# A change to a kernel

A Trainium2 kernel in raw Bass. Each change is traced through the code before it is run; then its result is given, and at the end why.

## The inputs

From the reference program:

~~~python
D_MODEL = 1024
BATCH = 1
SEQ = 256
DEPTH = 2
HEAD_DIM = 64
N_HEADS = D_MODEL // HEAD_DIM
MIX_WIDTH = N_HEADS * HEAD_DIM
H_FOX = 5
H_MOBA = 5
H_DIL = N_HEADS - H_FOX - H_MOBA
ROT_DIM = HEAD_DIM // 4
ROPE_THETA = 500000.0
Q_BLOCK = 128
FORGET_BIAS_INIT = 3.0
MOBA_BLOCK = 256
MOBA_TOPK = 3
MOBA_Q_CHUNK = 16
DIL_PATTERNS = ((128, 1), (512, 4), (2048, 16))
BAND_BLOCK = 128
D_FF = 3584
N_EXPERTS = 8
TOP_K = 2
MOE_ROW_BLOCK = 256
EPS = 1e-6
kernel_name = "hymba_fox_moba_dilated_moe"
_drawn_inputs = setup_inputs
def setup_inputs(seed: int = 0) -> dict:
    key = jax.random.key(seed)
    ks = iter(jax.random.split(key, 64))
    def nrm(shape, scale):
        return jax.random.normal(next(ks), shape, jnp.float32) * scale
    def gain(n):
        return 1.0 + nrm((n,), 0.02)
    inp = {"x": nrm((BATCH, SEQ, D_MODEL), 1.0)}
    for l in range(DEPTH):
        p = "l%d_" % l
        inp[p + "norm_mix"] = gain(D_MODEL)
        inp[p + "w_in"] = nrm((D_MODEL, 3 * MIX_WIDTH + H_FOX), D_MODEL ** -0.5)
        inp[p + "b_f"] = FORGET_BIAS_INIT + nrm((H_FOX,), 0.5)
        inp[p + "mix_gain"] = gain(MIX_WIDTH)
        inp[p + "w_out"] = nrm((MIX_WIDTH, D_MODEL), MIX_WIDTH ** -0.5)
        inp[p + "norm_ffn"] = gain(D_MODEL)
        if l % 2 == 0:
            inp[p + "w1"] = nrm((D_MODEL, D_FF), D_MODEL ** -0.5)
            inp[p + "w3"] = nrm((D_MODEL, D_FF), D_MODEL ** -0.5)
            inp[p + "w2"] = nrm((D_FF, D_MODEL), D_FF ** -0.5)
        else:
            inp[p + "w_router"] = nrm((D_MODEL, N_EXPERTS), D_MODEL ** -0.5)
            inp[p + "we1"] = nrm((N_EXPERTS, D_MODEL, D_FF), D_MODEL ** -0.5)
            inp[p + "we3"] = nrm((N_EXPERTS, D_MODEL, D_FF), D_MODEL ** -0.5)
            inp[p + "we2"] = nrm((N_EXPERTS, D_FF, D_MODEL), D_FF ** -0.5)
    inp["final_norm"] = gain(D_MODEL)
    return inp
def setup_inputs(seed=0):
    import zlib
    import numpy as np
    out = dict(_drawn_inputs(seed))
    spreads = {}
    factors = {'l1_norm_mix': 2.827, 'l1_norm_ffn': 2.845, 'final_norm': 2.986}
    for name, (base, spread) in spreads.items():
        noise = np.random.default_rng([zlib.crc32(name.encode()), seed]).standard_normal(out[name].shape)
        drawn = base * np.exp(spread * noise) if base else spread * noise
        out[name] = __import__('jax').numpy.asarray(drawn.astype(out[name].dtype))
    for name, factor in factors.items():
        out[name] = (out[name] * factor).astype(out[name].dtype)
    return out
~~~

## The kernel

This version passes the check below. Parts that the changes do not touch are left out, as marked.

~~~python
import concourse.bass as bass
from concourse import mybir
from contextlib import ExitStack
F32 = mybir.dt.float32
F32R = mybir.dt.float32r
I32 = mybir.dt.int32
U32 = mybir.dt.uint32
ALU = mybir.AluOpType
ACT = mybir.ActivationFunctionType
AX = mybir.AxisListType.X
P = 128
D = 1024
S = 256
HD = 64
NH = 16
H_FOX = 5
H_MOBA = 5
F = 3584
NE = 8
EPS = 1e-6
TT = S // P
KD = D // P
# ... lines 23 to 25 left out
GROUP = WIDE
# ... lines 27 to 36 left out
CAP = P
SCATTER_BANKS = (1, 3, 4, 5)
SCATTER, SPREAD = 3, 21
TRI = 3 * P
GROUPS = ((0, H_FOX * HD), (H_FOX * HD, (H_FOX + H_MOBA) * HD), ((H_FOX + H_MOBA) * HD, D))
C_ID, C_LT, C_ONE, C_IOTA = 0, 128, 256, 384
C_CAUSAL, C_UNION, C_MULT = 512, 512 + TRI, 512 + 2 * TRI
C_COS = 512 + 3 * TRI
C_SIN = C_COS + TT * HALF
C_SEL = C_SIN + TT * HALF
C_END = C_SEL + H_FOX * P
# ... lines 48 to 54 stand in the diff
         16: [("scores", 6), ("probs", 5), ("values", 4)], 17: [("scores", 7), ("probs", 6), ("values", 5)],
         18: [("turn", 2), ("probs", 7), ("values", 6)], 19: [("scores", 8), ("values", 7)],
         20: [("scores", 9), ("probs", 8)], 21: [("scores", 10), ("probs", 9), ("values", 8)],
         22: [("scores", 11), ("probs", 10), ("values", 9)], 23: [("probs", 11), ("values", 10)],
# ... lines 59 to 70 left out
        for half in range(2):
# ... lines 72 to 75 left out
def hybrid_trunk(nc, a, out):
    ctx = ExitStack()
    with ctx:
        def sb(name, shape, dt=F32):
            return ctx.enter_context(nc.sbuf_tensor(name, shape, dt))
        def sem(name):
            return ctx.enter_context(nc.semaphore(name))
# ... lines 83 to 88 left out
        hT_hi = sb("hT_hi", [P, KD, S], F32R)
        hT_lo = sb("hT_lo", [P, KD, S], F32R)
        gain = sb("gain", [P, D])
        work = sb("work", [P, TT * 3 * D + 2 * KD * S])
        hid = sb("hid", [P, TT, GROUP])
# ... lines 94 to 97 left out
        bf = sb("b_forget", [H_FOX, 1])
        wr = sb("w_router", [P, KD, NE])
        rope_t1 = sb("rope_t1", [P, 4 * HB * HALF])
        wf_cut = sb("w_forget_cut", [P, KD, 2, H_FOX], F32R)
        wr_cut = sb("w_router_cut", [P, KD, 2, NE], F32R)
        small = sb("small", [P, 320])
        idx8 = sb("idx8", [P, TT, 8], U32)
        counts = sb("counts", [1, 16], I32)
        ident = const[:, C_ID:C_ID + P]
        before = const[:, C_LT:C_LT + P]
        ones = const[:, C_ONE:C_ONE + P]
# ... lines 109 to 113 left out
        probs = hid[:, :, 0:TRI]
# ... lines 115 to 121 left out
        y_sb = work[:, o:o + D]
        hg_hi = hT_hi[:, :, 0:CAP]
        hg_lo = hT_lo[:, :, 0:CAP]
# ... lines 125 to 130 stand in the diff
        rinv = small[:, 112:144].rearrange("p (t h) -> p t h", t=TT)
        cT = small[:, 144:144 + TT * H_FOX].rearrange("p (t h) -> p t h", t=TT)
        lg = small[:, 160:176].rearrange("p (t e) -> p t e", t=TT)
        top = small[:, 176:192].rearrange("p (t e) -> p t e", t=TT)
# ... lines 135 to 140 left out
        dz = small[:, 288:290]
# ... lines 142 to 147 left out
        fox = early[0:H_FOX, 0:2 * S].rearrange("h (r t) -> h r t", r=2)
        rope_t = (h[:, :, :].rearrange("p t d -> p (t d)")[:, H_FOX * TRI:H_FOX * TRI + 4 * HB * HALF],
                  rope_t1[:, :])
        bank = [ctx.enter_context(nc.psum_tensor(f"bank{i}", [P, 512], F32)) for i in range(8)]
        const_in, x_in, small_in = sem("const_in"), sem("x_in"), sem("small_in")
        wf_in = sem("wf_in")
        gain_in = sem("gain_in")
        tile_in = [sem(f"tile_in{i}") for i in range(RAW_SLOTS)]
# ... lines 156 to 162 stand in the diff
                                                            sem("wr_hi_done"), sem("wr_cut_done"))
        forget_done, forget_ln, c_ready = sem("forget_done"), sem("forget_ln"), sem("c_ready")
        proj_by_act, proj_by_dve = sem("proj_by_act"), sem("proj_by_dve")
        bias_done, bias_ready = sem("bias_done"), sem("bias_ready")
        rope_by_dve, rope_by_pool = sem("rope_by_dve"), sem("rope_by_pool")
        pool_chain = sem("pool_chain")
        qk_tr_done, qkT_by_act, qkT_by_dve = sem("qk_tr_done"), sem("qkT_by_act"), sem("qkT_by_dve")
        scores_done, logits_ready, exp_done, weighted = (sem("scores_done"), sem("logits_ready"),
                                                         sem("exp_done"), sem("weighted"))
        probs_tr_done, probsT_ready, pv_done, o_ready = (sem("probs_tr_done"), sem("probsT_ready"),
                                                         sem("pv_done"), sem("o_ready"))
        silu_done, hid_done = sem("silu_done"), sem("hid_done")
        hid_tr_done, hidT_hi_done, hidT_done = sem("hid_tr_done"), sem("hidT_hi_done"), sem("hidT_done")
        router_done, top_ready, z_ready, mask_ready = (sem("router_done"), sem("top_ready"),
                                                       sem("z_ready"), sem("mask_ready"))
        pos_done, counts_ready = sem("pos_done"), sem("counts_ready")
        pick_ready = sem("pick_ready")
        gather_done, hg_hi_done, hg_ready = sem("gather_done"), sem("hg_hi_done"), sem("hg_ready")
        scatter_done, scatter_added = sem("scatter_done"), sem("scatter_added")
        gated_ready, spread_done, spread_ready = sem("gated_ready"), sem("spread_done"), sem("spread_ready")
        y_copied = sem("y_copied")
        out_ready, out_stored = sem("out_ready"), sem("out_stored")
        act_chain = sem("act_chain")
        dve_chain, dve_chain_pass, dve_chain_end = sem("dve_chain"), sem("dve_chain_pass"), sem("dve_chain_end")
        def linker(eng, s):
            n = [0]
            def link(ins):
                n[0] += 1
                ins.then_inc(s, 1)
                eng.wait_ge(s, n[0])
            return link
        MIX0 = (0, MIX_TILES + PER_FFN)
        FFN0 = (MIX_TILES, 2 * MIX_TILES + PER_FFN)
        silu_before_cut = {2 * (up_tile(g) + 2) + CUT_SLOTS - 1: g for g in range(NG)}
        mult_before_cut = {2 * (up_tile(g) + 4) + CUT_SLOTS - 1: g for g in range(NG)}
        hid_before_cut = {2 * (up_tile(g + 1) + 1 if g + 1 < NG else down_tile(g)) + CUT_SLOTS: g for g in range(NG)}
        def per_trip(trip, step):
            return 0 if isinstance(trip, int) and trip == 0 else trip * step
        def halves(n):
            return (2 * n, 2 * n + 1)
        def raw_half(m):
            n = m // 2
            return raw[:, n % RAW_SLOTS, (m % 2) * HALF_TILE:(m % 2 + 1) * HALF_TILE]
        split_tiles = [n0 + 2 * beta + half for n0 in MIX0 for beta, (kind, _) in enumerate(BLOCKS) if kind == "qk"
# ... lines 207 to 209 left out
        def cut_hi(act, m, trip=0):
# ... lines 211 to 214 left out
            act.copy(w_hi[:, m % CUT_SLOTS, :], raw_half(m)).then_inc(hi_done, 1)
        def cut_lo(dve, m, trip=0):
            dve.wait_ge(hi_done, m + 1 + per_trip(trip, 2 * PER_FFN))
            dve.tensor_tensor(w_lo[:, m % CUT_SLOTS, :], raw_half(m), w_hi[:, m % CUT_SLOTS, :].bitcast(F32),
                              ALU.subtract).then_inc(cut_done, 1)
        def block_out(beta, t):
            kind, b = BLOCKS[beta]
            if kind == "v":
                return qkv[:, t, 2 * D + b * WIDE:2 * D + (b + 1) * WIDE], bank[t][:, :]
            return (qkv[:, t, 0:2 * D].rearrange("p (s n) -> p s n", s=2)[:, :, b * HB * HD:(b + 1) * HB * HD],
                    bank[t][:, :].rearrange("p (s n) -> p s n", s=2))
# ... lines 226 to 244 left out
        def _(sp):
# ... lines 246 to 301 left out
            for t in range(TT):
                sp.wait_ge(out_ready, t + 1)
# ... lines 304 to 306 left out
        def _(pool):
# ... lines 308 to 311 left out
            for i, name in enumerate(order):
# ... lines 313 to 315 left out
                if i in (1, 4):
                    if i == 1:
                        pool.wait_ge(const_in, 16)
                    for beta, (kind, b) in enumerate(BLOCKS):
                        if kind == "qk" and b:
                            pool.wait_ge(proj_by_dve, 6 * (i // 3) + beta + 1)
                            rotate(pool, link, b, 1, rope_by_pool)
        @block.scalar
        def _(act):
            link = linker(act, act_chain)
            def copy_transposed(stage):
                for b in range(4):
# ... lines 328 to 346 stand in the diff
                    act.wait_ge(small_in, 16)
# ... lines 348 to 358 stand in the diff
                        lo, hi = (0, P) if t == 0 else (P, TRI)
                        row = probs[:, hh % 2, lo:hi]
                        ins = act.activation(row, row, ACT.Exp, bias=negmax[:, hh, t:t + 1],
                                             accum_out=rowsum[:, t, hh:hh + 1])
                    ins.then_inc(exp_done, 1)
                def copy_probsT(hh):
# ... lines 365 to 367 left out
                    act.copy(probsT[:, hh % 2, :], bank[4 + hh % 2][:, 0:TRI]).then_inc(probsT_ready, 1)
                for s in range(max(STEPS) + 1):
# ... lines 370 to 377 stand in the diff
                                       ACT.Copy, scale=HD ** -0.5).then_inc(qkT_by_act, 1)
                    for hh in steps(s, "probs"):
# ... lines 380 to 386 stand in the diff
            def silu(g, trip, tokens):
# ... lines 388 to 402 stand in the diff
                if m in silu_before_cut:
# ... lines 404 to 413 stand in the diff
                for half in range(2):
                    act.wait_ge(gather_done, per_trip(trip, 2) + half + 1)
                    act.copy(hg_hi[:, half * 4:half * 4 + 4, :], bank[4 + half][:, :].rearrange("p (k c) -> p k c", k=4)
                             ).then_inc(hg_hi_done, 1)
            def expert(pass_no, e, last):
# ... lines 419 to 429 left out
                for half in range(2):
                    act.copy(y_sb[:, half * 512:(half + 1) * 512], bank[6 + half][:, :]).then_inc(y_copied, 1)
# ... lines 432 to 442 left out
            act.wait_ge(counts_ready, 1)
            most = act.value_load(counts[0:1, NE:NE + 1], min_val=0, max_val=S)
# ... lines 445 to 473 stand in the diff
                    dve.tensor_tensor(hT_lo[:, 2 * b:2 * b + 2, :], bank[4 + b][:, :].rearrange("p (k t) -> p k t", k=2),
# ... lines 475 to 501 stand in the diff
                        for t in range(TT):
                            lo, hi = (0, P) if t == 0 else (P, TRI)
                            link(dve.scalar_tensor_tensor(out=fox_bias[:, hh, lo:hi], in0=src[:, 0:hi - lo],
# ... lines 505 to 507 left out
                def logits(hh):
# ... lines 509 to 511 left out
                    if hh < H_FOX:
                        bias = fox_bias[:, hh, :]
                    else:
                        c0 = C_CAUSAL if hh < H_FOX + H_MOBA else C_UNION
                        bias = const[:, c0:c0 + TRI]
                    for t in range(TT):
                        lo, hi = (0, P) if t == 0 else (P, TRI)
                        ins = dve.tensor_tensor_reduce(out=probs[:, hh % 2, lo:hi], in0=bank[2 + hh % 2][:, lo:hi],
# ... lines 520 to 524 left out
                def weight(hh):
                    dve.wait_ge(exp_done, NH * layer + hh + 1)
                    for t in range(TT):
                        lo, hi = (0, P) if t == 0 else (P, TRI)
                        row = probs[:, hh % 2, lo:hi]
                        ins = dve.tensor_tensor_reduce(out=row, in0=row, in1=const[:, C_MULT + lo:C_MULT + hi],
                                                       scale=1.0, scalar=0.0, op0=ALU.mult, op1=ALU.add,
                                                       accum_out=rowsum[:, t, hh:hh + 1])
                        if t == 0:
                            link(ins)
                    ins.then_inc(weighted, 1)
                def divide(q4):
                    dve.wait_ge(pv_done, NH * layer + 4 * q4 + 4)
                    link(dve.reciprocal(rinv[:, :, 4 * q4:4 * q4 + 4], rowsum[:, :, 4 * q4:4 * q4 + 4]))
                    src = bank[6 + q4 % 2][:, :].rearrange("p (t h d) -> p t h d", t=TT, h=4)
# ... lines 540 to 545 left out
                for s in range(max(STEPS) + 1):
                    for hh in steps(s, "probs"):
# ... lines 548 to 556 left out
                    if s % 4 == 0 and 0 < s <= PROJ_HALVES:
                        kind, b = BLOCKS[s // 4 - 1]
                        if kind == "qk" and b:
                            dve.wait_ge(proj_by_act, 6 * layer + s // 4)
# ... lines 561 to 567 stand in the diff
                                        bank[3][:, :].rearrange("p (c t) -> p c t", c=2)).then_inc(qkT_by_dve, 1)
                    for hh in steps(s, "scores"):
                        logits(hh)
# ... lines 571 to 575 left out
                for t in range(TT):
                    for i, (lo, hi) in enumerate(GROUPS):
                        link(dve.tensor_tensor_reduce(out=h[:, t, lo:hi], in0=o_tok[:, t, lo:hi],
# ... lines 579 to 585 stand in the diff
                        ins = dve.scalar_tensor_tensor(out=h[:, t, lo:hi], in0=o_tok[:, t, lo:hi],
                                                       scalar=rstd[:, 3 * t + i:3 * t + i + 1], in1=gm[:, lo:hi],
                                                       op0=ALU.mult, op1=ALU.mult)
                        if i < 2:
                            link(ins)
                    ins.then_inc(y_ready, 1)
                copy_transposed(3 * layer + 1)
                cut_lo(dve, 2 * n0 + 31)
                for half in range(2):
                    dve.wait_ge(half_used, 2 * (n0 + 12 + 2 * half + 2))
# ... lines 596 to 601 stand in the diff
            def hidden(g, trip, tokens):
                n = FFN0[0 if tokens == TT else 1]
                count = TT * g if tokens == TT else TT * NG + g
# ... lines 605 to 611 stand in the diff
                    dve.tensor_tensor(hidT_lo[:, t, :], bank[2 + t][:, :], hidT_hi[:, t, :].bitcast(F32), ALU.subtract
                                      ).then_inc(hidT_done, 1)
# ... lines 614 to 621 stand in the diff
                if m in mult_before_cut:
                    hidden(mult_before_cut[m], 0, TT)
                cut_lo(dve, 2 * FFN0[0] + m)
            dve.wait_ge(half_used, 2 * (FFN0[0] + PER_FFN))
            for t in range(TT):
# ... lines 627 to 635 stand in the diff
            by_part = bank[4][:, 0:TT * 2 * NE].rearrange("p (t u e) -> p t u e", t=TT, u=2)
            link(dve.tensor_copy(lg, by_part[:, :, 0, :]))
            link(dve.tensor_tensor(lg, lg, by_part[:, :, 1, :], ALU.add))
            for t in range(TT):
# ... lines 640 to 646 stand in the diff
            dve.tensor_tensor(mask, pick0, pick1, ALU.add).then_inc(mask_ready, 1)
            dve.wait_ge(mask_ready, 1)
            dve.wait_ge(z_ready, 1)
# ... lines 650 to 663 left out
            def experts(pass_no, link):
# ... lines 665 to 689 left out
                def expert(e, last):
                    trip = moe_trip(pass_no, e)
                    i = e + (NE + 1) * pass_no
                    for m in range(CUT_SLOTS, 2 * PER_FFN + CUT_SLOTS):
# ... lines 694 to 701 left out
                        if m == 2 * SPREAD - CUT_SLOTS:
                            for t in range(TT):
                                dve.tensor_scalar(
                                    gated[:, t, :], pick[:, bass.ds(e, 1), t, :].rearrange("p e c -> p (e c)"),
                                    gate[:, t, bass.ds(e, 1)], None, ALU.mult).then_inc(gated_ready, 1)
                        if m == 2 * (SPREAD + 1) + CUT_SLOTS:
                            dve.wait_ge(spread_done, trip + 1)
                            dve.tensor_copy(spread, bank[1][:, 0:S]).then_inc(spread_ready, 1)
# ... lines 710 to 717 left out
            dve.wait_ge(scatter_added, 4 * (NE + 1))
            most = dve.value_load(counts[0:1, NE:NE + 1], min_val=0, max_val=S)
            with dve.If(most > CAP):
# ... lines 721 to 727 stand in the diff
                for t in range(TT):
                    pe.wait_ge(ready, value + t + 1)
                    for k in range(KD):
                        c0 = (k % 2) * S + t * P
                        ins = pe.transpose(bank[4 + k // 2][:, c0:c0 + P], h[:, t, k * P:(k + 1) * P], ident)
                        if t == TT - 1 and k % 2 == 1:
                            ins.then_inc(tr_done, 1)
            def await_hT(stage):
                pe.wait_ge(hT_done, 4 * stage + 4)
            def await_cut(m, trip=0):
                pe.wait_ge(cut_done, m + 1 + per_trip(trip, 2 * PER_FFN))
# ... lines 739 to 743 left out
            def half_product(m, kk0, a_hi, a_lo, banks, trip=0):
                await_cut(m, trip)
                for t in range(len(banks)):
                    for k in range(KT // 2):
                        kk = kk0 + k
                        ins = product(banks[t][:, :], a_hi[:, kk, t * P:(t + 1) * P],
                                      a_lo[:, kk, t * P:(t + 1) * P], m, slice(k * WIDE, (k + 1) * WIDE),
                                      kk == 0, kk == KD - 1)
                ins.then_inc(half_used, 1)
# ... lines 753 to 755 left out
            def project(n0, c, banks):
                for half in range(2):
                    d_product(n0 + 2 * c + half, half, hT_hi, hT_lo, banks)
# ... lines 759 to 772 stand in the diff
                        pe.transpose(bank[4][:, t * H_FOX:(t + 1) * H_FOX], fox[:, 0, t * P:(t + 1) * P],
                                     ident[0:H_FOX, 0:H_FOX])
                    for hh in range(H_FOX):
                        ins = pe.matmul(bank[5 + hh // 2][:, (hh % 2) * S:(hh % 2 + 1) * S],
                                        const[0:H_FOX, C_SEL + hh * P:C_SEL + (hh + 1) * P], fox[:, 1, :],
                                        start=True, stop=True)
                    ins.then_inc(bias_done, 1)
                def turn(b):
# ... lines 781 to 784 left out
                    for which in range(2):
                        for cc in range(2):
                            for t in range(TT):
                                c0 = which * D + (2 * b + cc) * P
                                ins = pe.transpose(bank[2 + which][:, cc * S + t * P:cc * S + (t + 1) * P],
                                                   qkv[:, t, c0:c0 + P], ident)
                        ins.then_inc(qk_tr_done, 1)
                def scores(hh):
# ... lines 793 to 802 left out
                def transpose_probs(hh):
# ... lines 804 to 807 left out
                    else:
                        pe.wait_ge(weighted, (NH - H_FOX - H_MOBA) * layer + hh - H_FOX - H_MOBA + 1)
                    if hh >= 2:
                        pe.wait_ge(probsT_ready, NH * layer + hh - 1)
                    for blk in range(3):
                        ins = pe.transpose(bank[4 + hh % 2][:, blk * P:(blk + 1) * P],
                                           probs[:, hh % 2, blk * P:(blk + 1) * P], ident)
                    ins.then_inc(probs_tr_done, 1)
                def values(hh):
# ... lines 817 to 822 left out
                    c0 = (hh % 4) * HD
# ... lines 824 to 828 left out
                for s in range(max(STEPS) + 1):
                    if s % 4 == 0 and 0 < s <= PROJ_HALVES:
# ... lines 831 to 839 stand in the diff
                        elif kind == "scores":
                            scores(i)
                        elif kind == "probs":
# ... lines 843 to 846 left out
                await_hT(3 * layer + 1)
                for half in range(2):
                    project(n0 + 12, half, [bank[2 * half + t] for t in range(TT)])
            def swiglu(n0, trip, tokens, a_hi, a_lo, y_banks, behind):
                count = 0 if tokens == TT else TT * NG
                def transpose_hid(g):
                    for t in range(tokens):
                        pe.wait_ge(hid_done, count + tokens * g + t + 1 + per_trip(trip, NG))
                        for c in range(CH):
                            ins = pe.transpose(bank[2 + t][:, c * P:(c + 1) * P], hid[:, t, c * P:(c + 1) * P], ident)
                        ins.then_inc(hid_tr_done, 1)
                for j, (kind, g, half) in enumerate(ffn_order()):
                    n = n0 + j
                    if kind == "w1" and half == 0 and g:
                        pe.wait_ge(silu_done, count + tokens * g + per_trip(trip, NG))
                    if kind == "w3" and half == 0 and g:
                        pe.wait_ge(hidT_done, count + tokens * g + per_trip(trip, NG))
# ... lines 864 to 888 left out
            await_hT(2)
# ... lines 890 to 892 left out
            await_hT(5)
            pe.wait_ge(wr_cut_done, 1)
            for t in range(TT):
                for k in range(KD):
                    for part in (hT_hi, hT_lo):
                        ins = pe.matmul(bank[4][:, t * 2 * NE:(t + 1) * 2 * NE], part[:, k, t * P:(t + 1) * P],
                                        wr_cut[:, k, :, :].rearrange("p u e -> p (u e)"),
                                        start=(k == 0 and part is hT_hi), stop=(k == KD - 1 and part is hT_lo))
            ins.then_inc(router_done, 1)
            pe.wait_ge(mask_ready, 1)
            pe.matmul(bank[5][:, 0:NE], before, mask[:, 0, :], start=True, stop=True)
            pe.matmul(bank[5][:, NE:2 * NE], ones, mask[:, 0, :], start=True, stop=False)
# ... lines 905 to 910 stand in the diff
                        for t in range(TT):
                            rows = pick[:, bass.ds(e, 1), t, :].rearrange("p e c -> p (e c)")
                            kk = half * 4 + k
                            ins = pe.matmul(bank[4 + half][:, k * CAP:(k + 1) * CAP], h[:, t, kk * P:(kk + 1) * P],
                                            rows, start=(t == 0), stop=(t == TT - 1))
                    ins.then_inc(gather_done, 1)
# ... lines 917 to 923 left out
            def expert(pass_no, e, last):
# ... lines 925 to 927 left out
                def spread_gates():
                    pe.wait_ge(gated_ready, per_trip(trip, 2) + 2)
                    pe.wait_ge(scatter_added, 4 * i + 4)
                    for t in range(TT):
                        ins = pe.transpose(bank[1][:, t * P:(t + 1) * P], gated[:, t, :], ident)
                    ins.then_inc(spread_done, 1)
# ... lines 934 to 995 left out
~~~

## The check

Each version is built for the chip and then run in the instruction-level simulator with its race detector on. The run must end, and the outputs must be finite and agree with the reference within bounds. A version can fail by a data race, a semaphore race, a deadlock, NaN or inf, wrong values, a read of memory that it has not written, or a refusal by the build. The simulator fills memory that was never written with NaN and refuses most reads of bytes that still belong to an earlier tile.

## Change 1, to the kernel above

~~~diff
--- before.py
+++ after.py
@@ -48,7 +48,7 @@
 BLOCKS = (("qk", 0), ("v", 0), ("qk", 1), ("qk", 2), ("v", 1), ("qk", 3))
 PROJ_HALVES = 4 * len(BLOCKS)
 HB = 4
-STEPS = {3: [("bias", 0)], 5: [("turn", 0)], 6: [("scores", 0)], 7: [("scores", 1), ("probs", 0)],
+STEPS = {0: [("forget", 0)], 1: [("turn_forget", 0)], 3: [("bias", 0)], 5: [("turn", 0)], 6: [("scores", 0)], 7: [("scores", 1), ("probs", 0)],
          8: [("scores", 2), ("probs", 1), ("values", 0)], 9: [("scores", 3), ("probs", 2), ("values", 1)],
          10: [("probs", 3), ("values", 2)], 11: [("values", 3)],
          13: [("turn", 1)], 14: [("scores", 4)], 15: [("scores", 5), ("probs", 4)],
@@ -125,6 +125,9 @@
         ss = small[:, 0:8]
         rstd = small[:, 8:16]
         newton = small[:, 306:314]
+        rstd_x = small[:, 314:316]
+        square = hid[:, :, :].rearrange("p t n -> p (t n)")
+        forget_tok = small[:, 256:256 + TT * H_FOX].rearrange("p (t h) -> p t h", t=TT)
         negmax = small[:, 16:48].rearrange("p (h t) -> p h t", t=TT)
         rowmax = small[:, 48:80].rearrange("p (h t) -> p h t", t=TT)
         rowsum = small[:, 80:112].rearrange("p (t h) -> p t h", t=TT)
@@ -156,7 +159,9 @@
         hi_done, cut_done, half_used = sem("hi_done"), sem("cut_done"), sem("half_used")
         h_ready = sem("h_ready")
         y_ready = sem("y_ready")
-        var_ready, root_ready = sem("var_ready"), sem("root_ready")
+        var_ready, root_ready, rstd_ready = sem("var_ready"), sem("root_ready"), sem("rstd_ready")
+        h_scaled = sem("h_scaled")
+        forget_tok_done, forget_tok_ready = sem("forget_tok_done"), sem("forget_tok_ready")
         tr_done = sem("tr_done")
         hT_hi_done, hT_done = sem("hT_hi_done"), sem("hT_done")
         wf_hi_done, wf_cut_done, wr_hi_done, wr_cut_done = (sem("wf_hi_done"), sem("wf_cut_done"),
@@ -328,19 +333,19 @@
                     act.wait_ge(tr_done, 4 * stage + b + 1)
                     act.copy(hT_hi[:, 2 * b:2 * b + 2, :], bank[4 + b][:, :].rearrange("p (k t) -> p k t", k=2)
                              ).then_inc(hT_hi_done, 1)
-            def root(norm_no, n):
+            def root(norm_no, r):
                 act.wait_ge(var_ready, norm_no + 1)
-                link(act.activation(rstd[:, 0:n], ss[:, 0:n], ACT.Ln))
-                act.activation(rstd[:, 0:n], rstd[:, 0:n], ACT.Exp, scale=-0.5).then_inc(root_ready, 1)
+                link(act.activation(r, ss[:, 0:r.shape[1]], ACT.Ln))
+                act.activation(r, r, ACT.Exp, scale=-0.5).then_inc(root_ready, 1)
             def mixer(layer):
                 n0 = MIX0[layer]
                 act.wait_ge(wf_in, 32 * (layer + 1))
                 act.copy(wf_cut[:, :, 0, :], wf[:, :, :]).then_inc(wf_hi_done, 1)
-                root(3 * layer, TT)
                 if not layer:
                     for m in halves(0):
                         cut_hi(act, m)
                 copy_transposed(3 * layer)
+                root(3 * layer, rstd_x)
                 if not layer:
                     for m in halves(1):
                         cut_hi(act, m)
@@ -348,11 +353,12 @@
                     act.copy(wr_cut[:, :, 0, :], wr[:, :, :]).then_inc(wr_hi_done, 1)
                 for s in range(4, CUT_SLOTS):
                     cut_hi(act, 2 * n0 + s)
-                act.wait_ge(forget_done, layer + 1)
-                link(act.activation(fox[:, 0, :], bank[4][0:H_FOX, 0:S], ACT.Identity, bias=bf[:, :]))
-                link(act.activation(fox[:, 1, :], fox[:, 0, :], ACT.Abs))
-                link(act.activation(fox[:, 1, :], fox[:, 1, :], ACT.Exp, scale=-1.0))
-                act.activation(fox[:, 1, :], fox[:, 1, :], ACT.Ln, bias=1.0).then_inc(forget_ln, 1)
+                def forget_logarithm():
+                    act.wait_ge(forget_done, layer + 1)
+                    link(act.activation(fox[:, 0, :], bank[4][0:H_FOX, 0:S], ACT.Identity, bias=bf[:, :]))
+                    link(act.activation(fox[:, 1, :], fox[:, 0, :], ACT.Abs))
+                    link(act.activation(fox[:, 1, :], fox[:, 1, :], ACT.Exp, scale=-1.0))
+                    act.activation(fox[:, 1, :], fox[:, 1, :], ACT.Ln, bias=1.0).then_inc(forget_ln, 1)
                 def exps(hh):
                     act.wait_ge(logits_ready, NH * layer + hh + 1)
                     for t in range(TT):
@@ -370,8 +376,12 @@
                     if s < PROJ_HALVES:
                         if s % 4 == 3:
                             act.wait_ge(half_used, 2 * n0 + s + 1)
-                            act.copy(*block_out(s // 4, 0)).then_inc(proj_by_act, 1)
+                            act.wait_ge(rstd_ready, 3 * layer + 1)
+                            act.activation(*block_out(s // 4, 0), ACT.Copy, scale=rstd_x[:, 0:1]
+                                           ).then_inc(proj_by_act, 1)
                         cut_hi(act, 2 * n0 + s + CUT_SLOTS)
+                    if s == 1:
+                        forget_logarithm()
                     for b in steps(s, "turn"):
                         act.wait_ge(qk_tr_done, 2 * (4 * layer + b) + 1)
                         act.activation(qkT[:, 2 * b:2 * b + 2, :], bank[2][:, :].rearrange("p (c t) -> p c t", c=2),
@@ -380,7 +390,7 @@
                         copy_probsT(hh)
                     for hh in steps(s, "scores"):
                         exps(hh)
-                root(3 * layer + 1, 3 * TT)
+                root(3 * layer + 1, rstd[:, 0:3 * TT])
                 copy_transposed(3 * layer + 1)
                 for m in halves(n0 + 15)[1:] + halves(FFN0[layer]) + halves(FFN0[layer] + 1):
                     cut_hi(act, m)
@@ -388,15 +398,17 @@
                 n = FFN0[0 if tokens == TT else 1]
                 act.wait_ge(half_used, 2 * (n + up_tile(g) + 2) + per_trip(trip, 2 * PER_FFN))
                 for t in range(tokens):
-                    act.activation(hid[:, t, :], bank[t][:, :], ACT.Silu).then_inc(silu_done, 1)
+                    scale = rstd_x[:, t:t + 1] if tokens == TT else 1.0
+                    act.activation(hid[:, t, :], bank[t][:, :], ACT.Silu, scale=scale).then_inc(silu_done, 1)
             def hid_hi(count, trip, tokens):
                 for t in range(tokens):
                     act.wait_ge(hid_tr_done, count + t + 1 + per_trip(trip, NG))
                     act.copy(hidT_hi[:, t, :], bank[2 + t][:, :]).then_inc(hidT_hi_done, 1)
             mixer(0)
             n0 = FFN0[0]
-            root(2, TT)
             copy_transposed(2)
+            root(2, rstd_x)
+            act.wait_ge(rstd_ready, 3)
             for m in range(4, 2 * PER_FFN + 4):
                 if m in hid_before_cut:
                     hid_hi(TT * hid_before_cut[m], 0, TT)
@@ -404,10 +416,13 @@
                     silu(silu_before_cut[m], 0, TT)
                 cut_hi(act, 2 * n0 + m)
             mixer(1)
-            root(5, TT)
             copy_transposed(5)
+            root(5, rstd_x)
             for m in range(4, CUT_SLOTS):
                 cut_hi(act, 2 * FFN0[1] + m)
+            act.wait_ge(rstd_ready, 6)
+            for t in range(TT):
+                act.activation(h[:, t, :], h[:, t, :], ACT.Copy, scale=rstd_x[:, t:t + 1]).then_inc(h_scaled, 1)
             act.wait_ge(top_ready, 1)
             act.activation(z, dz, ACT.Exp).then_inc(z_ready, 1)
             def gathered_hi(trip):
@@ -445,29 +460,43 @@
             with act.If(most > CAP):
                 experts(1)
                 act.nop()
-            root(6, TT)
+            root(6, rstd_x)
         @block.vector
         def _(dve):
             link = linker(dve, dve_chain)
             def await_gain(i):
                 dve.wait_ge(gain_in, 16 * (i + 1))
                 return gain[:, :]
-            def inverse_root(norm_no, n, link):
+            def variance(norm_no, n):
                 dve.tensor_scalar(ss[:, 0:n], ss[:, 0:n], EPS, None, ALU.add).then_inc(var_ready, 1)
+            def inverse_root(norm_no, r, link):
+                n = r.shape[1]
                 dve.wait_ge(root_ready, norm_no + 1)
-                link(dve.tensor_tensor(newton[:, 0:n], rstd[:, 0:n], rstd[:, 0:n], ALU.mult))
+                link(dve.tensor_tensor(newton[:, 0:n], r, r, ALU.mult))
                 link(dve.tensor_tensor(newton[:, 0:n], newton[:, 0:n], ss[:, 0:n], ALU.mult))
                 link(dve.tensor_scalar(newton[:, 0:n], newton[:, 0:n], -0.5, 1.5, ALU.mult, ALU.add))
-                link(dve.tensor_tensor(rstd[:, 0:n], rstd[:, 0:n], newton[:, 0:n], ALU.mult))
-            def norm(gain_no, done, link):
+                dve.tensor_tensor(r, r, newton[:, 0:n], ALU.mult).then_inc(rstd_ready, 1)
+                dve.wait_ge(rstd_ready, norm_no + 1)
+            def sum_squares(t, link):
+                link(dve.tensor_tensor_reduce(out=square, in0=x[:, t, :], in1=x[:, t, :], scale=1.0 / D, scalar=0.0,
+                                              op0=ALU.mult, op1=ALU.add, accum_out=ss[:, t:t + 1]))
+            def gained(gain_no, t):
+                dve.tensor_tensor(h[:, t, :], x[:, t, :], await_gain(gain_no), ALU.mult).then_inc(h_ready, 1)
+            def norm_products(norm_no):
+                sum_squares(0, link)
+                copy_transposed(norm_no)
+                sum_squares(1, link)
+                variance(norm_no, TT)
+                inverse_root(norm_no, rstd_x, link)
+            def final_norm(link):
                 for t in range(TT):
-                    link(dve.tensor_tensor_reduce(out=h[:, t, :], in0=x[:, t, :], in1=x[:, t, :], scale=1.0 / D, scalar=0.0,
-                                                  op0=ALU.mult, op1=ALU.add, accum_out=ss[:, t:t + 1]))
-                inverse_root(gain_no, TT, link)
-                g = await_gain(gain_no)
+                    sum_squares(t, link)
+                variance(6, TT)
+                inverse_root(6, rstd_x, link)
+                g = await_gain(6)
                 for t in range(TT):
-                    dve.scalar_tensor_tensor(out=h[:, t, :], in0=x[:, t, :], scalar=rstd[:, t:t + 1], in1=g,
-                                             op0=ALU.mult, op1=ALU.mult).then_inc(done, 1)
+                    dve.scalar_tensor_tensor(out=h[:, t, :], in0=x[:, t, :], scalar=rstd_x[:, t:t + 1], in1=g,
+                                             op0=ALU.mult, op1=ALU.mult).then_inc(out_ready, 1)
             def copy_transposed(stage):
                 for b in range(4):
                     dve.wait_ge(hT_hi_done, 4 * stage + b + 1)
@@ -475,27 +504,35 @@
                                       hT_hi[:, 2 * b:2 * b + 2, :].bitcast(F32), ALU.subtract).then_inc(hT_done, 1)
             def mixer(layer):
                 n0 = MIX0[layer]
-                norm(3 * layer, h_ready, link)
+                if not layer:
+                    for t in range(TT):
+                        gained(0, t)
+                    norm_products(0)
                 dve.wait_ge(wf_hi_done, layer + 1)
                 dve.tensor_tensor(wf_cut[:, :, 1, :], wf[:, :, :], wf_cut[:, :, 0, :].bitcast(F32), ALU.subtract
                                   ).then_inc(wf_cut_done, 1)
                 if not layer:
-                    for m in halves(0):
-                        cut_lo(dve, m)
-                copy_transposed(3 * layer)
-                if not layer:
-                    for m in halves(1):
+                    for m in halves(0) + halves(1):
                         cut_lo(dve, m)
                     dve.wait_ge(wr_hi_done, 1)
                     dve.tensor_tensor(wr_cut[:, :, 1, :], wr[:, :, :], wr_cut[:, :, 0, :].bitcast(F32), ALU.subtract
                                       ).then_inc(wr_cut_done, 1)
                 for s in range(4, CUT_SLOTS):
                     cut_lo(dve, 2 * n0 + s)
-                dve.wait_ge(forget_ln, layer + 1)
-                link(dve.tensor_scalar(fox[:, 0, :], fox[:, 0, :], 0.0, None, ALU.min))
-                link(dve.tensor_tensor(fox[:, 1, :], fox[:, 0, :], fox[:, 1, :], ALU.subtract))
-                link(dve.tensor_tensor_scan(fox[:, 0, :], ones[0:H_FOX, 0:1].to_broadcast([H_FOX, S]), fox[:, 1, :], 0.0, ALU.mult, ALU.add))
-                dve.tensor_scalar(fox[:, 1, :], fox[:, 0, :], -1.0, None, ALU.mult).then_inc(c_ready, 1)
+                def forget_logits():
+                    dve.wait_ge(forget_tok_done, layer + 1)
+                    parts = bank[5][:, 0:TT * 2 * H_FOX].rearrange("p (t u h) -> p t u h", t=TT, u=2)
+                    link(dve.tensor_copy(forget_tok, parts[:, :, 0, :]))
+                    link(dve.tensor_tensor(forget_tok, forget_tok, parts[:, :, 1, :], ALU.add))
+                    dve.tensor_tensor(forget_tok, forget_tok, rstd_x.unsqueeze(2).to_broadcast([P, TT, H_FOX]),
+                                      ALU.mult).then_inc(forget_tok_ready, 1)
+                def cumulate():
+                    dve.wait_ge(forget_ln, layer + 1)
+                    link(dve.tensor_scalar(fox[:, 0, :], fox[:, 0, :], 0.0, None, ALU.min))
+                    link(dve.tensor_tensor(fox[:, 1, :], fox[:, 0, :], fox[:, 1, :], ALU.subtract))
+                    link(dve.tensor_tensor_scan(fox[:, 0, :], ones[0:H_FOX, 0:1].to_broadcast([H_FOX, S]),
+                                                fox[:, 1, :], 0.0, ALU.mult, ALU.add))
+                    dve.tensor_scalar(fox[:, 1, :], fox[:, 0, :], -1.0, None, ALU.mult).then_inc(c_ready, 1)
                 def fox_biases(heads):
                     for hh in heads:
                         src = bank[5 + hh // 2][:, (hh % 2) * S:(hh % 2 + 1) * S]
@@ -561,7 +598,12 @@
                             rotate(dve, link, b, 0, rope_by_dve)
                     if s < PROJ_HALVES and s % 4 == 3:
                         dve.wait_ge(half_used, 2 * n0 + s + 1)
-                        dve.tensor_copy(*block_out(s // 4, 1)).then_inc(proj_by_dve, 1)
+                        dst, src = block_out(s // 4, 1)
+                        dve.tensor_scalar(dst, src, rstd_x[:, 1:2], None, ALU.mult).then_inc(proj_by_dve, 1)
+                    if s == 0:
+                        forget_logits()
+                    if s == 2:
+                        cumulate()
                     for b in steps(s, "turn"):
                         dve.wait_ge(qk_tr_done, 2 * (4 * layer + b) + 2)
                         dve.tensor_copy(qkT[:, KD + 2 * b:KD + 2 * b + 2, :],
@@ -579,7 +621,8 @@
                                                       in1=o_tok[:, t, lo:hi], scale=1.0 / (hi - lo), scalar=0.0,
                                                       op0=ALU.mult, op1=ALU.add,
                                                       accum_out=ss[:, 3 * t + i:3 * t + i + 1]))
-                inverse_root(3 * layer + 1, 6, link)
+                variance(3 * layer + 1, 3 * TT)
+                inverse_root(3 * layer + 1, rstd[:, 0:3 * TT], link)
                 gm = await_gain(3 * layer + 1)
                 for t in range(TT):
                     for i, (lo, hi) in enumerate(GROUPS):
@@ -596,6 +639,8 @@
                     for t in range(TT):
                         xs = x[:, t, half * 512:(half + 1) * 512]
                         link(dve.tensor_tensor(xs, xs, bank[2 * half + t][:, :], ALU.add))
+                        if half:
+                            gained(3 * layer + 2, t)
                     if half == 0:
                         for m in halves(FFN0[layer]) + halves(FFN0[layer] + 1):
                             cut_lo(dve, m)
@@ -605,7 +650,11 @@
                 dve.wait_ge(half_used, 2 * (n + up_tile(g) + 4) + per_trip(trip, 2 * PER_FFN))
                 for t in range(tokens):
                     dve.wait_ge(silu_done, count + t + 1 + per_trip(trip, NG))
-                    dve.tensor_tensor(hid[:, t, :], hid[:, t, :], bank[2 + t][:, :], ALU.mult).then_inc(hid_done, 1)
+                    if tokens == TT:
+                        dve.scalar_tensor_tensor(out=hid[:, t, :], in0=bank[2 + t][:, :], scalar=rstd_x[:, t:t + 1],
+                                                 in1=hid[:, t, :], op0=ALU.mult, op1=ALU.mult).then_inc(hid_done, 1)
+                    else:
+                        dve.tensor_tensor(hid[:, t, :], hid[:, t, :], bank[2 + t][:, :], ALU.mult).then_inc(hid_done, 1)
             def hid_lo(count, trip, tokens):
                 for t in range(tokens):
                     dve.wait_ge(hidT_hi_done, count + t + 1 + per_trip(trip, NG))
@@ -614,8 +663,7 @@
             dve.wait_ge(x_in, 16)
             dve.wait_ge(const_in, 16)
             mixer(0)
-            norm(2, h_ready, link)
-            copy_transposed(2)
+            norm_products(2)
             for m in range(4, 2 * PER_FFN + 4):
                 if m in hid_before_cut:
                     hid_lo(TT * hid_before_cut[m], 0, TT)
@@ -627,9 +675,10 @@
                 for half in range(2):
                     xs = x[:, t, half * 512:(half + 1) * 512]
                     link(dve.tensor_tensor(xs, xs, bank[4 + 2 * t + half][:, :], ALU.add))
+                gained(3, t)
+            norm_products(3)
             mixer(1)
-            norm(5, h_ready, link)
-            copy_transposed(5)
+            norm_products(5)
             for m in range(4, CUT_SLOTS):
                 cut_lo(dve, 2 * FFN0[1] + m)
             dve.wait_ge(router_done, 1)
@@ -640,7 +689,8 @@
                 link(dve.max(top[:, t, :], lg[:, t, :]))
                 link(dve.max_index(idx8[:, t, :], top[:, t, :], lg[:, t, :]))
             link(dve.tensor_copy(idf, idx8[:, :, :]))
-            dve.tensor_tensor(dz, top[:, :, 1], top[:, :, 0], ALU.subtract).then_inc(top_ready, 1)
+            link(dve.tensor_tensor(dz, top[:, :, 1], top[:, :, 0], ALU.subtract))
+            dve.tensor_tensor(dz, dz, rstd_x, ALU.mult).then_inc(top_ready, 1)
             for t in range(TT):
                 link(dve.tensor_scalar(pick0[:, t, :], iota[:, 0:NE], idf[:, t, 0:1], None, ALU.is_equal))
                 link(dve.tensor_scalar(pick1[:, t, :], iota[:, 0:NE], idf[:, t, 1:2], None, ALU.is_equal))
@@ -721,7 +771,7 @@
                 experts(1, linker(dve, dve_chain_pass))
                 dve.wait_ge(scatter_added, 8 * (NE + 1))
                 dve.nop()
-            norm(6, out_ready, linker(dve, dve_chain_end))
+            final_norm(linker(dve, dve_chain_end))
         @block.tensor
         def _(pe):
             def transpose_tokens(stage, ready, value):
@@ -759,14 +809,22 @@
             def mixer(layer):
                 n0 = MIX0[layer]
                 transpose_tokens(3 * layer, h_ready, 4 * layer)
-                await_hT(3 * layer)
-                pe.wait_ge(wf_cut_done, layer + 1)
-                for k in range(KD):
-                    for w_part, part in ((0, hT_hi), (1, hT_hi), (0, hT_lo)):
-                        ins = pe.matmul(bank[4][0:H_FOX, 0:S], wf_cut[:, k, w_part, :], part[:, k, :],
-                                        start=(k == 0 and w_part == 0 and part is hT_hi),
-                                        stop=(k == KD - 1 and part is hT_lo))
-                ins.then_inc(forget_done, 1)
+                def forget():
+                    pe.wait_ge(wf_cut_done, layer + 1)
+                    await_hT(3 * layer)
+                    for t in range(TT):
+                        for k in range(KD):
+                            for part in (hT_hi, hT_lo):
+                                ins = pe.matmul(bank[5][:, t * 2 * H_FOX:(t + 1) * 2 * H_FOX],
+                                                part[:, k, t * P:(t + 1) * P],
+                                                wf_cut[:, k, :, :].rearrange("p u h -> p (u h)"),
+                                                start=(k == 0 and part is hT_hi), stop=(k == KD - 1 and part is hT_lo))
+                    ins.then_inc(forget_tok_done, 1)
+                def turn_forget():
+                    pe.wait_ge(forget_tok_ready, layer + 1)
+                    for t in range(TT):
+                        ins = pe.transpose(bank[4][0:H_FOX, t * P:(t + 1) * P], forget_tok[:, t, :], ident)
+                    ins.then_inc(forget_done, 1)
                 def bias():
                     pe.wait_ge(c_ready, layer + 1)
                     for t in range(TT):
@@ -831,9 +889,15 @@
                         pe.wait_ge(proj_by_act, 6 * layer + s // 4)
                         pe.wait_ge(proj_by_dve, 6 * layer + s // 4)
                     if s < PROJ_HALVES:
+                        if s < 4:
+                            pe.wait_ge(hT_done, 4 * 3 * layer + s + 1)
                         half_product(2 * n0 + s, (s % 4) * (KT // 2), hT_hi, hT_lo, [bank[t] for t in range(TT)])
                     for kind, i in STEPS.get(s, ()):
-                        if kind == "bias":
+                        if kind == "forget":
+                            forget()
+                        elif kind == "turn_forget":
+                            turn_forget()
+                        elif kind == "bias":
                             bias()
                         elif kind == "turn":
                             turn(i)
@@ -905,6 +969,7 @@
             pe.matmul(bank[5][:, NE:2 * NE], before, mask[:, 1, :], start=False, stop=True)
             pe.matmul(bank[6][0:1, 0:NE], ones[:, 0:1], mask[:, 0, :], start=True, stop=False)
             pe.matmul(bank[6][0:1, 0:NE], ones[:, 0:1], mask[:, 1, :], start=False, stop=True).then_inc(pos_done, 1)
+            pe.wait_ge(h_scaled, TT)
             def gather(e):
                 for half in range(2):
                     for k in range(4):
~~~

### Trace

1. Hunks, in order.
- STEPS gains `("forget", 0)` at s=0 and `("turn_forget", 0)` at s=1.
- New views: `rstd_x` small[314:316], `square` over all of `hid`, `forget_tok` small[256:266].
- New semaphores: rstd_ready, h_scaled, forget_tok_done, forget_tok_ready.
- ACT: `root` takes a view and follows copy_transposed for norms 0, 2, 3 and 5; the forget logarithm moves to s=1; the projection copy and silu take rstd_x as scale; h is scaled before the gather.
- DVE: `norm` splits into `gained` (h = x·gain, incrementing h_ready) and `norm_products` (sum of squares into `square`, ss, Newton step). `gained` moves into the residual-add loops: banks 2*half+t in the mixer, banks 4+2t+half after the dense FFN. The forget logits, their scan and `hidden` change; dz is scaled.
- PE: forget becomes token-major in bank 5 with a transpose into bank 4; projections wait on hT_done per block; one wait on h_scaled.

2. Sizes. rstd_x ends at column 316 of 320, and newton is 306:314 with at most 6 used, so they do not touch. `square` is out for x[:, t, :], 1024 wide. `hid` holds TT*GROUP elements with GROUP = WIDE. The two calls of `project` cover the 1024 columns of D, and bank-wide outputs give WIDE=512, so 2*512=1024 matches. The other views in 256:288 are on omitted lines, so overlap there stays unseen.

3. Layer 0 start, is there a wait cycle? DVE: gained(0,0) and gained(0,1) make h_ready 2, sum_squares(0), then copy_transposed(0) waits for hT_hi_done 1..4. ACT: wf_hi, cut_hi 0 and 1, then copy_transposed(0) on tr_done 1..4. PE transposes on h_ready 1 and 2. ACT then enters root(0) on var_ready 1, which DVE issues after its four hT_done and sum_squares(1). DVE waits root_ready 1, which ACT gives. No edge points backwards.

4. h_ready totals: gained(0) brings 2, gained(2) 4, gained(3) 6, gained(5) 8. `transpose_tokens(3 * layer, h_ready, 4 * layer)` in layer 1 waits for 5 and then 6. The counts agree.

5. Projection wait: s=0..3 waits `hT_done >= 12*layer + s + 1`. Half s consumes kk = 2s, 2s+1 (KT//2 = 2 covers 8 in four halves), which is block b=s of copy_transposed. Later s come after s=3 on the same PE queue. Sufficient.

6. Forget. PE awaits all four hT_done before writing bank 5, and those increments follow both ACT's and DVE's reads of banks 4..7. The group for t=0 is finished before t=1's start flag clears the bank's bits, and closed data remains. DVE sums the parts, multiplies by rstd_x with shape [P,2,5], and increments forget_tok_ready. PE transposes [128,5] into bank 4 partitions 0..4, and ACT reads after forget_done. Bias writes to bank 5 at s=3 wait on c_ready, downstream of those reads. Does DVE wait out of order? forget_logits at s=0 needs only PE's s=0, cumulate at s=2 needs ACT's s=1. It flows.

7. `square` against earlier users of hid. In norm_products(2), probs were last read by PE transposes, and DVE has since waited on half_used for the output projection, later on PE's in-order matmul stream. In norm_products(3) the wait for `2 * (FFN0[0] + PER_FFN)` plays the same role. Closed.

8. h written early in the mixer: is h still being read? gained(2,t) runs at half=1, after half_used for the last projection, later than the stage-1 transposes on PE. Could the released PE then hurt a PSUM reader? After gained(2,0), h_ready=3 lets PE transpose token 0 into banks 4..7. DVE's outstanding add for t=1, half=1 reads bank[2*1+1]=3. Disjoint banks, harmless.

9. The same question after the dense FFN:
`for t in range(TT)`: `link(dve.tensor_tensor(xs, xs, bank[4 + 2 * t + half][:, :], ALU.add))` for half 0, 1; then `gained(3, t)`.
Trip t=0 reads banks 4 and 5, then gained(3,0) increments h_ready from 4 to 5. Trip t=1 has still to read banks 6 and 7.
PE in mixer(1) opens with `transpose_tokens(3, h_ready, 4)`: t=0 does `pe.wait_ge(ready, 5)`, then for k in 0..7 transposes to `bank[4 + k // 2][:, c0:c0 + P]` with c0=(k%2)*256. So k=4,5 write bank 6 and k=6,7 write bank 7, columns 0:128 and 256:384.

10. Does anything hold those four transposes until DVE's t=1 adds finish? The only printed wait before them is h_ready 5, and it precedes the adds. h_ready 6 is asked only at t=1. PE's own FFN matmuls into banks 6 and 7 are older on its queue and say nothing of DVE's reads. Formerly h_ready came from `norm(3)`, after every linked add. The call lines 890 to 892 are omitted; no printed semaphore covers just these adds, since they increment dve_chain, for DVE's own use. DVE issues the bank 6 add immediately after gained(3,0), while PE reaches bank 6 after four transposes. Overlap in time is natural, too.
PE writes and DVE reads of the same bytes in banks 6 and 7 are thus unordered. The Trainium skill's PSUM page adds that a TensorE write beside a VectorE read in one bank and quadrant is a collision error, and that the reader may get wrong data. If PE wins, token 1's residual takes transposed values.

11. Remaining places. rstd_x is rewritten by root(3) only after var_ready 4, which DVE issues after its last `hidden`, itself behind silu_done, so scale readers are done. ss is reused only after root_ready. In the MoE head, dz gets a link before its scaling, and top-2 order is unaffected by a positive row factor. ACT rewrites h after rstd_ready 6, which follows DVE's copy_transposed(5) and therefore tr_done; PE gathers after h_scaled 2. `hidden` has one PSUM tensor input, bank 2+t, with hid in SBUF. final_norm writes `square` after the scatter waits. None adds a fault.

12. Weighing. The forecast is a data race at the entry to layer 1's mixer: token 0's transposes into banks 6 and 7 against the token 1 residual adds. The missing order exists on every schedule, so the race detector should report it before any output comparison. Wrong values would only be its consequence. The omitted PE lines are the residual doubt.

Verdict before the run: it fails with a data race (chance of passing: 5 in 100).

### Result

The version failed with a data race.

~~~text
PsumBankConflict: PSUM bank conflict (core 0): PE WRITE(bank6) and the earlier DVE READ(bank6) both use PSUM bank 6, partitions 0-31, and nothing orders them: the earlier instruction is DVE instruction #377 and engine PE is only synchronized with DVE instructions through #376.
Prior Instruction I-4010 : DVE TensorTensor out=[dt.float32@x_res_set+1024:[[2048, 128], [1, 512]]] in=[dt.float32@x_res_set+1024:[[2048, 128], [1, 512]], dt.float32@bank6_set:[[512, 128], [1, 512]]] op=AluOpType.add  update:S[dve_chain]++1
Current Instruction I-7857 :  PE Matmult out=[dt.float32@bank6_set:[[512, 128], [1, 128]]] in=[dt.float32@const_set:[[2336, 128], [1, 128]], dt.float32@h_tok_set+512:[[2048, 128], [1, 128]]] start_tensor_calc=True stop_tensor_calc=True is_transpose=True tile_size=(128, 128) tile_position=(0, 0) 
~~~

## Trying a fix

Steps 9 and 10 found this fault: DVE instruction #377 is token 1's `TensorTensor` add reading bank6, while PE's `Matmult` transposing token 0 knows DVE only through #376, which is `gained(3, 0)`. Both `gained(3, t)` calls must follow all linked adds.

~~~diff
--- before.py
+++ after.py
@@ -676,4 +676,5 @@
                     xs = x[:, t, half * 512:(half + 1) * 512]
                     link(dve.tensor_tensor(xs, xs, bank[4 + 2 * t + half][:, :], ALU.add))
+            for t in range(TT):
                 gained(3, t)
             norm_products(3)
~~~

Every add is linked, so DVE has seen all reads of banks 4 to 7 complete before `gained(3, 0)` raises `h_ready` to 5. The totals stay 5 and 6, and no new wait can form a cycle. In `mixer` the early product stands beside reads of bank 3 only, which stage transposes into banks 4 to 7 never touch. The remaining risk is a later fault in layer 1 or in left-out lines, such as gain loads or views sharing `small`, hidden so far. Chance of passing: 84 in 100.

The patched version passed the check.

The run confirms that the race is gone, with no second fault behind it; the patched version was not run on a chip. The patch cures the fault: every read of banks 4 to 7 now precedes both increments. It gives up the overlap of token 0's transposes with token 1's adds. A wait for `h_ready` 6 before token 0's k=4 would keep part of that overlap, though no run tested it. So the try's "must" was stricter than the rule: only PE's writes to banks 6 and 7 have to follow token 1's adds.

## Why change 1 failed

The deciding rule, from the message and the Trainium skill's PSUM page, is that two engines need an order per bank and quadrant. The page reports a collision error and wrong data for TensorE writes beside VectorE reads, so results on a chip could be wrong too (not run). Before the change, `norm(3)` raised h_ready only after all the linked adds, and that protected these lines.

The trace in hindsight. The forecast was right, and steps 9 and 10 decided it. Bank 7, named in step 10, has the same missing order; the message reports bank 6. Step 2's doubt about 256:266 rested on left-out lines; the patched version keeps that placement and passed. Step 10's doubt about the left-out PE lines is settled by the message: no wait there covers the add.

To carry over. When a per-token increment moves inside a loop that still reads PSUM for later tokens, list the banks that the released engine writes for the first token and compare them with those still unread.
